# Weight staging reworked to half-chunk loads, with the temporary, rotary and conv scratch tiles re-budgeted in the two-layer encoder kernel

A Trainium2 kernel in Tile, reviewed for correctness before it was run.

## The reference

~~~python
import jax, jax.numpy as jnp
from jax import lax
import numpy as np
D_MODEL = 1024
BATCH = 1
SEQ = 512
DEPTH = 2
HEAD_DIM = 64
ATTN_WIDTH = D_MODEL // 2
CONV_WIDTH = D_MODEL - ATTN_WIDTH
N_ATTN_HEADS = ATTN_WIDTH // HEAD_DIM
N_CONV_GROUPS = CONV_WIDTH // HEAD_DIM
IN_PROJ_WIDTH = 3 * ATTN_WIDTH + 3 * CONV_WIDTH
CONV_K = 3
ROPE_DIM = HEAD_DIM // 4
ROPE_THETA = 500000.0
DILATED_BRANCHES = ((128, 1), (512, 4), (2048, 16))
FFN_HIDDEN = ((8 * D_MODEL // 3 + 255) // 256) * 256
RMS_EPS = 1e-6
NEG_INF = -1e30
kernel_name = "hybrid_dilated_attn_shortconv_encoder"
def rms_norm(x, g):
    xf = x.astype(jnp.float32)
    y = xf * lax.rsqrt(jnp.mean(xf * xf, axis=-1, keepdims=True) + RMS_EPS)
    return (y * g.astype(jnp.float32)).astype(x.dtype)
def rotary_tables(positions):
    inv_freq = ROPE_THETA ** (-jnp.arange(0, ROPE_DIM, 2, dtype=jnp.float32) / ROPE_DIM)
    ang = positions.astype(jnp.float32)[..., None] * inv_freq
    return jnp.cos(ang)[:, None], jnp.sin(ang)[:, None]
def apply_partial_rotary(t, cos, sin):
    tf = t.astype(jnp.float32)
    half = ROPE_DIM // 2
    t1 = tf[..., :half]
    t2 = tf[..., half:ROPE_DIM]
    out = jnp.concatenate([t1 * cos - t2 * sin, t2 * cos + t1 * sin, tf[..., ROPE_DIM:]], axis=-1)
    return out.astype(t.dtype)
def banded_attention(q, k, v, half):
    L, dh = q.shape[-2], q.shape[-1]
    lead = q.shape[:-2]
    nb = -(-L // half)
    lp = nb * half
    pad_q = [(0, 0)] * len(lead) + [(0, lp - L), (0, 0)]
    pad_kv = [(0, 0)] * len(lead) + [(half, lp - L + half), (0, 0)]
    qb = jnp.pad(q, pad_q).reshape(*lead, nb, half, dh).astype(jnp.float32)
    def windows(t):
        tb = jnp.pad(t, pad_kv).reshape(*lead, nb + 2, half, dh).astype(jnp.float32)
        return jnp.concatenate([tb[..., :-2, :, :], tb[..., 1:-1, :, :], tb[..., 2:, :, :]], axis=-2)
    kw = windows(k)
    vw = windows(v)
    s = jnp.einsum('...nqd,...nkd->...nqk', qb, kw) * (dh ** -0.5)
    qi = jnp.arange(nb)[:, None] * half + jnp.arange(half)[None, :]
    ki = jnp.arange(nb)[:, None] * half + jnp.arange(3 * half)[None, :] - half
    valid = (jnp.abs(qi[:, :, None] - ki[:, None, :]) <= half) & ((ki >= 0) & (ki < L))[:, None, :]
    s = jnp.where(valid, s, NEG_INF)
    lse = jax.nn.logsumexp(s, axis=-1)
    p = jnp.exp(s - lse[..., None])
    o = jnp.einsum('...nqk,...nkd->...nqd', p, vw)
    o = o.reshape(*lead, lp, dh)[..., :L, :]
    lse = lse.reshape(*lead, lp)[..., :L]
    return o, lse
def dilated_mixture_attention(q, k, v):
    b, h, s, dh = q.shape
    outs, lses = [], []
    for window, dil in DILATED_BRANCHES:
        L = s // dil
        half = window // (2 * dil)
        def by_residue(t):
            return t.reshape(b, h, L, dil, dh).swapaxes(2, 3)
        o, lse = banded_attention(by_residue(q), by_residue(k), by_residue(v), half)
        outs.append(o.swapaxes(2, 3).reshape(b, h, s, dh))
        lses.append(lse.swapaxes(2, 3).reshape(b, h, s))
    w = jax.nn.softmax(jnp.stack(lses, axis=0), axis=0)
    o = jnp.sum(w[..., None] * jnp.stack(outs, axis=0), axis=0)
    return o.astype(q.dtype)
def short_conv(u, w):
    c = u.shape[-1]
    return lax.conv_general_dilated(
        u, w.reshape(CONV_K, 1, c).astype(u.dtype), window_strides=(1,),
        padding=[(CONV_K // 2, CONV_K // 2)], dimension_numbers=('NWC', 'WIO', 'NWC'),
        feature_group_count=c)
def setup_inputs(seed: int = 0) -> dict:
    key = jax.random.key(seed)
    ks = jax.random.split(key, 16)
    f32 = jnp.float32
    def gain(k, shape):
        return 1.0 + 0.02 * jax.random.normal(k, shape, f32)
    x = jax.random.normal(ks[0], (BATCH, SEQ, D_MODEL), f32)
    offsets = jax.random.randint(ks[1], (BATCH, 1), 0, 1024, dtype=jnp.int32)
    positions = (jnp.arange(SEQ, dtype=jnp.int32)[None, :] + offsets).astype(jnp.int32)
    return {
        "x": x,
        "positions": positions,
        "pre_mix_norm": gain(ks[2], (DEPTH, D_MODEL)),
        "w_in": jax.random.normal(ks[3], (DEPTH, D_MODEL, IN_PROJ_WIDTH), f32) * D_MODEL ** -0.5,
        "conv_w": jax.random.normal(ks[4], (DEPTH, CONV_K, CONV_WIDTH), f32) * CONV_K ** -0.5,
        "attn_out_norm": gain(ks[5], (DEPTH, ATTN_WIDTH)),
        "conv_out_norm": gain(ks[6], (DEPTH, CONV_WIDTH)),
        "w_out": jax.random.normal(ks[7], (DEPTH, D_MODEL, D_MODEL), f32) * D_MODEL ** -0.5,
        "post_mix_norm": gain(ks[8], (DEPTH, D_MODEL)),
        "pre_ffn_norm": gain(ks[9], (DEPTH, D_MODEL)),
        "w_gate_up": jax.random.normal(ks[10], (DEPTH, D_MODEL, 2 * FFN_HIDDEN), f32) * D_MODEL ** -0.5,
        "w_down": jax.random.normal(ks[11], (DEPTH, FFN_HIDDEN, D_MODEL), f32) * FFN_HIDDEN ** -0.5,
        "post_ffn_norm": gain(ks[12], (DEPTH, D_MODEL)),
    }
def reference(x, positions, pre_mix_norm, w_in, conv_w, attn_out_norm, conv_out_norm,
              w_out, post_mix_norm, pre_ffn_norm, w_gate_up, w_down, post_ffn_norm):
    b, s, _ = x.shape
    cos, sin = rotary_tables(positions)
    split_points = np.cumsum([ATTN_WIDTH] * 3 + [CONV_WIDTH] * 2).tolist()
    def heads(t):
        return t.reshape(b, s, N_ATTN_HEADS, HEAD_DIM).transpose(0, 2, 1, 3)
    for l in range(DEPTH):
        h = rms_norm(x, pre_mix_norm[l])
        proj = jnp.einsum('bsd,de->bse', h, w_in[l])
        q, k, v, conv_u, gate_b, gate_c = jnp.split(proj, split_points, axis=-1)
        q = apply_partial_rotary(heads(q), cos, sin)
        k = apply_partial_rotary(heads(k), cos, sin)
        attn = dilated_mixture_attention(q, k, heads(v))
        attn = attn.transpose(0, 2, 1, 3).reshape(b, s, ATTN_WIDTH)
        conv_y = gate_b * short_conv(gate_c * conv_u, conv_w[l])
        merged = jnp.concatenate([rms_norm(attn, attn_out_norm[l]),
                                  rms_norm(conv_y, conv_out_norm[l])], axis=-1)
        mix = jnp.einsum('bse,ed->bsd', merged, w_out[l])
        x = x + rms_norm(mix, post_mix_norm[l])
        h = rms_norm(x, pre_ffn_norm[l])
        g, u = jnp.split(jnp.einsum('bsd,df->bsf', h, w_gate_up[l]), 2, axis=-1)
        f = jnp.einsum('bsf,fd->bsd', jax.nn.silu(g) * u, w_down[l])
        x = x + rms_norm(f, post_ffn_norm[l])
    return x
_drawn_inputs = setup_inputs
def setup_inputs(seed=0):
    import zlib
    import numpy as np
    out = dict(_drawn_inputs(seed))
    spreads = {}
    factors = {'attn_out_norm': 3.064, 'conv_out_norm': 3.359, 'post_ffn_norm': 3.426}
    for name, (base, spread) in spreads.items():
        noise = np.random.default_rng([zlib.crc32(name.encode()), seed]).standard_normal(out[name].shape)
        drawn = base * np.exp(spread * noise) if base else spread * noise
        out[name] = __import__('jax').numpy.asarray(drawn.astype(out[name].dtype))
    for name, factor in factors.items():
        out[name] = (out[name] * factor).astype(out[name].dtype)
    return out
~~~

## The kernel before

This version deadlocked:

~~~text
DeadlockException: Deadlock detected!
Tile gain_548_2362 (needed by I-2363, InstDMACopy from kernel.py::80) is waiting for a slot of tag 'gain' of pool 'sb' (bufs=2); all of that tag's slots are held by gain_428_1890, gain_429_1892.
Tile u_299_1323 (needed by I-1324, InstTensorCopy from kernel.py::422) is waiting for a slot of tag 'u' of pool 'sb' (bufs=1); all of that tag's slots are held by u_252_1145.
Tile acc_301_1326 (needed by I-1334, InstMatmult from kernel.py::123) is waiting for a slot of tag 'acc' of pool 'ps' (bufs=4); all of that tag's slots are held by acc_211_974, acc_253_1147, acc_254_1148, acc_300_1325.
Tile wh_323_1417 (needed by I-1419, InstTensorCopy from kernel.py::113) is waiting for a slot of tag 'wh' of pool 'sb' (bufs=4); all of that tag's slots are held by wh_236_1066, wh_255_1149, wh_282_1249, wh_302_1327.
Tile raw_371_1603 (needed by I-1604, InstDMACopy from kernel.py::67) is waiting for a slot of tag 'raw' of pool 'sb' (bufs=2); all of that tag's slots are held by raw_281_1247, raw_322_1415.
If the tiles on a line above must be live at the same time, raise bufs= for their tag or give some of them another tag.
  line 644, in kernel: with tile.TileContext(nc, schedule_with_timeline_sim=True) as tc:
~~~

~~~python
from contextlib import ExitStack
import numpy as np
import concourse.bass as bass
import concourse.tile as tile
from concourse import mybir
from concourse._compat import with_exitstack
from concourse.masks import make_identity
F32 = mybir.dt.float32
F32R = mybir.dt.float32r
I32 = mybir.dt.int32
AF = mybir.ActivationFunctionType
ALU = mybir.AluOpType
PSUM = bass.MemoryType.PSUM
P = 128
S = 512
D = 1024
DEPTH = 2
NT = S // P
KT = D // P
FFN = 2816
MT = FFN // P
NCHUNK = 49
EPS = 1e-6
MAGIC = 12582912.0
C_ATT, C_CNV, C_TAP = 0, 4, 8
RAW_AHEAD, LOOK, WBUFS = 1, 3, 4
POOL_CHUNKS = (2, 16, 17, 18, 48)
NDIRECT = 6
PACE = (1, 1, 2)
def _pi_parts():
    two_pi = 2.0 * np.pi
    parts = []
    rest = two_pi
    for _ in range(2):
        m, e = np.frexp(rest)
        p = np.ldexp(np.floor(np.ldexp(m, 11)), int(e) - 11)
        parts.append(float(p))
        rest -= p
    parts.append(float(np.float32(rest)))
    return parts
@with_exitstack
def encoder(ctx: ExitStack, tc: tile.TileContext, x, pos, freqs, mask, cols, rows, w, out):
    nc = tc.nc
    cpool = ctx.enter_context(tc.tile_pool(name="cpool", bufs=1))
    sb = ctx.enter_context(tc.tile_pool(name="sb", bufs=1))
    ps = ctx.enter_context(tc.tile_pool(name="ps", bufs=1, space=PSUM))
    uid = [0]
    def nm(base):
        uid[0] += 1
        return f"{base}_{uid[0]}"
    def big(shape, dt=F32):
        return sb.tile(shape, dt, tag="big", bufs=12, name=nm("big"))
    def tmp(shape, dt=F32):
        return sb.tile(shape, dt, tag="tmp", bufs=4, name=nm("tmp"))
    def mid(shape, dt=F32):
        return sb.tile(shape, dt, tag="mid", bufs=3, name=nm("mid"))
    def small(n, dt=F32):
        return sb.tile([P, n], dt, tag="small", bufs=24, name=nm("small"))
    def bank(tag):
        return ps.tile([P, 512], F32, tag=tag, bufs={"acc": 4, "att": 3, "pv": 1}[tag], name=nm(tag))
    x_sb = []
    raws = {}
    def load_raw(c, pieces=1):
        raws[c] = sb.tile([P, 2048], F32, tag="raw", bufs=RAW_AHEAD + 1, name=nm("raw"))
        n = 2048 // pieces
        for i in range(pieces):
            nc.sync.dma_start(raws[c][:, i * n:i * n + n], w[c][:, i * n:i * n + n])
            yield
    tc.keep_in_program_order(nc.scalar.preload_act_table_set("natural_log_exp_and_others"))
    g0_row = sb.tile([1, D], F32, tag="gain", bufs=2, name="g0_row")
    nc.scalar.dma_start(g0_row, rows[0, 0:1])
    loads = [load_raw(0, 2), load_raw(1, 2)]
    for t in range(NT):
        xt = cpool.tile([P, D], F32, tag=f"x{t}", name=f"x{t}")
        nc.sync.dma_start(xt, x[t * P:(t + 1) * P, :])
        x_sb.append(xt)
        next(loads[t // 2])
    def load_row(l, i):
        g = sb.tile([P, D], F32, tag="gain", bufs=2, name=nm("gain"))
        nc.scalar.dma_start(g, rows[l, i].partition_broadcast(P))
        return g
    ident = cpool.tile([P, P], F32, tag="ident", name="ident")
    make_identity(nc, ident)
    col_sb = cpool.tile([P, DEPTH, 20], F32, tag="cols", name="col_sb")
    nc.scalar.dma_start(col_sb, cols)
    pos_sb = cpool.tile([P, NT], I32, tag="pos", name="pos_sb")
    nc.scalar.dma_start(pos_sb, pos)
    frq_sb = cpool.tile([P, 8], F32, tag="frq", name="frq_sb")
    nc.scalar.dma_start(frq_sb, freqs.partition_broadcast(P))
    mask_sb = cpool.tile([P, 896], F32, tag="mask", name="mask_sb")
    nc.scalar.dma_start(mask_sb, mask)
    eps_sb = cpool.tile([P, 1], F32, tag="eps", name="eps_sb")
    nc.gpsimd.memset(eps_sb, EPS)
    ones = cpool.tile([P, 2], F32, tag="ones", name="ones")
    nc.gpsimd.memset(ones, 1.0)
    one_row = cpool.tile([1, P], F32, tag="one_row", name="one_row")
    nc.gpsimd.memset(one_row, 1.0)
    gain0 = [bank("att") for _ in range(2)]
    def spread_gain():
        for f in range(2):
            nc.tensor.matmul(gain0[f], one_row, g0_row[:, f * 512:f * 512 + 512], start=True, stop=True)
    halves = {}
    def split_half(i):
        if i >= 2 * DEPTH * NCHUNK or i in halves:
            return
        n = i // 2
        for c in range(n, min(n + RAW_AHEAD, DEPTH * NCHUNK - 1) + 1):
            if c not in raws:
                next(load_raw(c))
        src = raws[n][:, (i % 2) * 1024:(i % 2) * 1024 + 1024]
        hi = sb.tile([P, 1024], F32R, tag="wh", bufs=WBUFS, name=nm("wh"))
        lo = sb.tile([P, 1024], F32R, tag="wl", bufs=WBUFS, name=nm("wl"))
        nc.scalar.copy(hi, src)
        (nc.gpsimd if n % NCHUNK in POOL_CHUNKS else nc.vector).tensor_sub(lo, src, hi.bitcast(F32))
        halves[i] = (hi, lo)
    def take(n, h, keep=None):
        i = 2 * n + h
        keep = i if keep is None else keep
        for k in range(i, min(i + LOOK, keep + WBUFS - 1) + 1):
            split_half(k)
        return halves[i]
    def mm3(o, sh, sl, mh, ml, start, stop):
        nc.tensor.matmul(o, sh, mh, start=start, stop=False)
        nc.tensor.matmul(o, sh, ml, start=False, stop=False)
        nc.tensor.matmul(o, sl, mh, start=False, stop=stop)
    def mean_part(s, n):
        u = small(1)
        v = small(1)
        nc.vector.tensor_scalar(u, s, 1.0 / n, EPS, op0=ALU.mult, op1=ALU.add)
        nc.vector.tensor_scalar(v, u, -0.5, None, op0=ALU.mult)
        return u, v
    def rsqrt_mean(s, n, k=1, part=None):
        v = small(k)
        y = small(k)
        t = small(k)
        u0, v0 = (eps_sb, -0.5 * EPS) if part is None else part
        nc.scalar.activation(y, s, AF.Ln, scale=1.0 / n, bias=u0)
        nc.vector.tensor_scalar(v, s, -0.5 / n, v0, op0=ALU.mult, op1=ALU.add)
        nc.scalar.activation(y, y, AF.Exp, scale=-0.5)
        r = small(k)
        if k == 1:
            nc.vector.scalar_tensor_tensor(t, y, v, y, op0=ALU.mult, op1=ALU.mult)
        else:
            nc.vector.tensor_mul(t, y, y)
            nc.vector.tensor_mul(t, t, v)
        nc.vector.scalar_tensor_tensor(r, t, 1.5, y, op0=ALU.add, op1=ALU.mult)
        return r
    def log_table():
        tc.keep_in_program_order(nc.scalar.preload_act_table_set("natural_log_exp_and_others"))
    def new_hT():
        return [[big([P, 4, S], F32R) for _ in range(2)] for _ in range(2)]
    def normed(t, gain):
        h = mid([P, D])
        ss = small(1)
        nc.scalar.activation(h, x_sb[t], AF.Square, accum_out=ss)
        r = rsqrt_mean(ss, D)
        if isinstance(gain, list):
            for f in range(2):
                c = slice(f * 512, f * 512 + 512)
                nc.vector.scalar_tensor_tensor(h[:, c], x_sb[t][:, c], r, gain[f], op0=ALU.mult, op1=ALU.mult)
        else:
            nc.vector.scalar_tensor_tensor(h, x_sb[t], r, gain, op0=ALU.mult, op1=ALU.mult)
        return h
    def transposed(t, h, hT, tag):
        for g in range(2):
            b = bank(tag)
            for k in range(4):
                nc.tensor.transpose(b[:, k * P:(k + 1) * P], h[:, (4 * g + k) * P:(4 * g + k + 1) * P], ident)
            b4 = b.rearrange("p (k t) -> p k t", k=4)
            hi = hT[0][g][:, :, t * P:(t + 1) * P]
            lo = hT[1][g][:, :, t * P:(t + 1) * P]
            nc.scalar.copy(hi, b4)
            nc.vector.tensor_sub(lo, b4, hi.bitcast(F32))
    def pair_part(n, accs, hT, c0, c1, step=None, keep=None):
        for kt in range(KT):
            hi, lo = take(n, kt // 4, keep)
            for m in range(2):
                b = (kt % 4) * 256 + m * P
                mm3(accs[m][:, c0:c1], hi[:, b:b + P], lo[:, b:b + P], hT[0][kt // 4][:, kt % 4, c0:c1],
                    hT[1][kt // 4][:, kt % 4, c0:c1], kt == 0, kt == KT - 1)
            if step is not None:
                step()
    def pair_full(n, hT, step=None):
        accs = [bank("acc"), bank("acc")]
        pair_part(n, accs, hT, 0, S, step)
        return accs
    def rotary_values():
        posf = small(NT)
        nc.vector.tensor_copy(posf, pos_sb)
        ang = cpool.tile([P, NT, 8], F32, tag="ang", name="ang")
        for t in range(NT):
            nc.vector.tensor_scalar(ang[:, t, :], frq_sb, posf[:, t:t + 1], None, op0=ALU.mult)
        a = ang.rearrange("p t f -> p (t f)")
        k = small(32)
        kc = small(32)
        nc.vector.tensor_scalar(k, a, float(1.0 / (2 * np.pi)), MAGIC, op0=ALU.mult, op1=ALU.add)
        nc.vector.tensor_scalar(k, k, -MAGIC, None, op0=ALU.add)
        nc.vector.tensor_scalar(kc, k, 1.0 / 2048.0, MAGIC, op0=ALU.mult, op1=ALU.add)
        nc.vector.tensor_scalar(kc, kc, -MAGIC, 2048.0, op0=ALU.add, op1=ALU.mult)
        nc.vector.tensor_sub(k, k, kc)
        parts = _pi_parts()
        for c in parts:
            for kk in (kc, k):
                nc.vector.scalar_tensor_tensor(a, kk, -c, a, op0=ALU.mult, op1=ALU.add)
        nc.vector.tensor_scalar(k, a, float(1.0 / (2 * np.pi)), MAGIC, op0=ALU.mult, op1=ALU.add)
        nc.vector.tensor_scalar(k, k, -MAGIC, None, op0=ALU.add)
        for c in parts:
            nc.vector.scalar_tensor_tensor(a, k, -c, a, op0=ALU.mult, op1=ALU.add)
        lim = 3.1415925
        nc.vector.tensor_scalar(a, a, lim, -lim, op0=ALU.min, op1=ALU.max)
        sn = cpool.tile([P, NT, 8], F32, tag="sn", name="sn")
        cs = cpool.tile([P, NT, 8], F32, tag="cs", name="cs")
        nc.scalar.activation(sn, ang, AF.Sin)
        nc.vector.scalar_tensor_tensor(a, a, -1.0, a, op0=ALU.mult, op1=ALU.max)
        nc.vector.tensor_scalar(a, a, -1.0, float(np.pi / 2), op0=ALU.mult, op1=ALU.add)
        nc.scalar.activation(cs, ang, AF.Sin)
        return cs, sn
    def rotary_tables(cs, sn):
        tabs = []
        for which in range(2):
            nat = mid([P, NT, P])
            nc.gpsimd.memset(nat, 1.0 - which)
            src = sn if which else cs
            for hd in range(2):
                lo8 = nat[:, :, hd * 64:hd * 64 + 8]
                hi8 = nat[:, :, hd * 64 + 8:hd * 64 + 16]
                if which:
                    nc.vector.tensor_scalar(lo8, src, -1.0, None, op0=ALU.mult)
                else:
                    nc.vector.tensor_copy(lo8, src)
                nc.vector.tensor_copy(hi8, src)
            b = bank("att")
            for t in range(NT):
                nc.tensor.transpose(b[:, t * P:(t + 1) * P], nat[:, t, :], ident)
            tab = cpool.tile([P, S], F32, tag=f"rot{which}", name=f"rot{which}")
            nc.scalar.copy(tab, b)
            tabs.append(tab)
        return tabs
    SWAP = [(i + 8) % 16 if i < 16 else i for i in range(32)]
    def rope_split(accs, tabs, qk):
        rot = [tmp([P, S]) for _ in range(2)]
        swp = [tmp([P, S]) for _ in range(2)]
        for i in range(2):
            nc.vector.tensor_mul(rot[i], accs[i], tabs[0])
            yield
            nc.vector.stream_shuffle(swp[i], accs[i], SWAP)
            yield
        for i in range(2):
            nc.vector.tensor_mul(swp[i], swp[i], tabs[1])
            yield
            nc.vector.tensor_add(rot[i], rot[i], swp[i])
            nc.scalar.copy(qk[:, 2 * i, :], rot[i])
            yield
            nc.vector.tensor_sub(qk[:, 2 * i + 1, :], rot[i], qk[:, 2 * i, :].bitcast(F32))
            yield
    def finish_merged(src, idx, gcol, merged, kt, sq):
        hi = merged[kt // 2][:, kt % 2, 0, :]
        lo = merged[kt // 2][:, kt % 2, 1, :]
        nc.scalar.activation(hi, src, AF.Copy, scale=gcol)
        nc.vector.scalar_tensor_tensor(lo, src, gcol, hi.bitcast(F32), op0=ALU.mult, op1=ALU.subtract)
        if idx == 0:
            nc.scalar.activation(sq, src, AF.Square)
        else:
            t = tmp([P, S])
            nc.scalar.activation(t, src, AF.Square)
            nc.gpsimd.tensor_add(sq, sq, t)
    background = []
    def run_background(n=None):
        while background and n != 0:
            try:
                next(background[0])
                n = None if n is None else n - 1
            except StopIteration:
                background.pop(0)
    def attention(l, qks, V, merged, sq):
        state = {"tail": None}
        def scores(pair, qt, hd):
            r = slice(hd * 64, hd * 64 + 64)
            qk = qks[pair]
            q0 = qt * P
            sc = bank("att")
            mm3(sc, qk[r, 0, q0:q0 + P], qk[r, 1, q0:q0 + P], qk[r, 2, :], qk[r, 3, :], True, True)
            sm = tmp([P, S])
            mx = small(1)
            off = 384 - P * qt
            nc.vector.tensor_tensor_reduce(sm, sc, mask_sb[:, off:off + S], 1.0, -3e38,
                                           op0=ALU.add, op1=ALU.max, accum_out=mx)
            neg = small(1)
            nc.vector.tensor_scalar(neg, mx, -0.125, None, op0=ALU.mult)
            den = small(1)
            nc.scalar.activation(sm, sm, AF.Exp, bias=neg, scale=0.125, accum_out=den)
            rden = small(1)
            nc.vector.reciprocal(rden, den)
            nc.vector.tensor_scalar(sm, sm, rden, None, op0=ALU.mult)
            return sm
        def turned(sm, dst):
            tp = bank("att")
            for k in range(NT):
                nc.tensor.transpose(tp[:, k * P:(k + 1) * P], sm[:, k * P:(k + 1) * P], ident)
            nc.scalar.copy(dst, tp.rearrange("p (k q) -> p k q", k=NT))
        def weighted(pair, half, PT, o):
            for k in range(NT):
                for hd in range(2):
                    hc = (2 * pair + hd) * 64
                    nc.tensor.matmul(o[hd * 64:hd * 64 + 64, half * 256:half * 256 + 256],
                                     V[:, k, hc:hc + 64], PT[hd][:, k, :], start=k == 0, stop=k == NT - 1)
            if half == 1:
                finish_merged(o, pair, col_sb[:, l, C_ATT + pair:C_ATT + pair + 1], merged, pair, sq)
        waiting = []
        o = None
        for pair in range(4):
            for half in range(2):
                PT = None
                for qi in range(2):
                    for hd in range(2):
                        sm = scores(pair, 2 * half + qi, hd)
                        yield
                        if len(waiting) >= 1:
                            waiting.pop(0)()
                            yield
                        if PT is None:
                            PT = [mid([P, NT, 2 * P]) for _ in range(2)]
                            if half == 0:
                                o = bank("pv")
                        def stage(sm=sm, dst=PT[hd][:, :, qi * P:(qi + 1) * P], last=qi == 1 and hd == 1,
                                  a=(pair, half, PT, o)):
                            turned(sm, dst)
                            if last:
                                state["tail"] = a
                        waiting.append(stage)
                        if state["tail"] is not None and not (qi == 0 and hd == 0):
                            weighted(*state["tail"])
                            state["tail"] = None
                            yield
        while waiting:
            waiting.pop(0)()
            yield
        weighted(*state["tail"])
    def conv_tile(i, u, b, c, merged, l, sq):
        tap = col_sb[:, l, C_TAP + 3 * i:C_TAP + 3 * i + 3]
        z = tmp([P, S])
        nc.vector.tensor_mul(z, c, u)
        yield
        y = tmp([P, S])
        nc.vector.tensor_scalar(y, z, tap[:, 1:2], None, op0=ALU.mult)
        yield
        nc.vector.scalar_tensor_tensor(y[:, 1:], z[:, :S - 1], tap[:, 0:1], y[:, 1:], op0=ALU.mult, op1=ALU.add)
        yield
        nc.vector.scalar_tensor_tensor(y[:, :S - 1], z[:, 1:], tap[:, 2:3], y[:, :S - 1], op0=ALU.mult, op1=ALU.add)
        yield
        nc.vector.tensor_mul(y, y, b)
        yield
        finish_merged(y, i, col_sb[:, l, C_CNV + i:C_CNV + i + 1], merged, 4 + i, sq)
    def row_scales(sq, tag):
        b = bank(tag)
        for t in range(NT):
            nc.tensor.matmul(b[:, 2 * t:2 * t + 2], sq[:, t * P:(t + 1) * P], ones, start=True, stop=True)
        s = small(8)
        nc.vector.tensor_copy(s, b[:, 0:8])
        return rsqrt_mean(s, 512, 8)
    def in_proj_attention(l, hT, h, tables):
        base = l * NCHUNK
        V = big([P, NT, S])
        accs = [None] * NT
        def values(t, g):
            if accs[t] is None:
                accs[t] = bank("acc")
            for kt in range(4 * g, 4 * g + 4):
                hi, lo = take(base + g, (kt % 4) // 2, 2 * base if t < NT - 1 else None)
                c = (kt % 2) * 512
                mm3(accs[t], hT[0][g][:, kt % 4, t * P:(t + 1) * P], hT[1][g][:, kt % 4, t * P:(t + 1) * P],
                    hi[:, c:c + 512], lo[:, c:c + 512], kt == 0, kt == KT - 1)
            if g == 1:
                nc.scalar.copy(V[:, t, :], accs[t])
        if h[0] is not None:
            order = ["T0", (0, 0), "T1", (1, 0), (0, 1), (1, 1), "T2", (2, 0), (2, 1), "T3", (3, 0), (3, 1)]
        else:
            order = [(0, 0), (0, 1), "T2", (1, 0), (1, 1), "T3", (2, 0), (2, 1), (3, 0), (3, 1)]
        for o in order:
            if isinstance(o, str):
                transposed(int(o[1]), h[int(o[1])], hT, "acc")
            else:
                values(*o)
        if tables is None:
            tables = rotary_tables(*rotary_values())
            log_table()
        qks = [None] * 4
        merged = [None] * 4
        sq_a = sb.tile([P, S], F32, tag="sqa", bufs=1, name=nm("sqa"))
        sq_c = sb.tile([P, S], F32, tag="sqc", bufs=1, name=nm("sqc"))
        att = attention(l, qks, V, merged, sq_a)
        count = [0]
        def advance():
            for _ in range(PACE[count[0] % len(PACE)]):
                next(att, None)
            run_background(2)
            count[0] += 1
        for j in range(4):
            if j == 1:
                merged[0:2] = [big([P, 2, 2, S], F32R) for _ in range(2)]
            seen = [0]
            def step():
                seen[0] += 1
                if j > 1 or (j == 1 and seen[0] > 6):
                    advance()
                elif j == 1:
                    run_background(2)
            accs = pair_full(base + 2 + j, hT, step)
            qk = big([P, 4, S], F32R)
            background.append(rope_split(accs, tables, qk))
            qks[j] = qk
        merged[2:4] = [big([P, 2, 2, S], F32R) for _ in range(2)]
        kinds = ["u", "c", "b"] * 4
        held = {}
        for n in range(6):
            accs = pair_full(base + 6 + n, hT, advance)
            for m in range(2):
                i, kind = divmod(2 * n + m, 3)
                kind = "ucb"[kind]
                if kind == "u":
                    t = sb.tile([P, S], F32, tag="u", bufs=1, name=nm("u"))
                    nc.scalar.copy(t, accs[m])
                    held["u", i] = t
                else:
                    held[kind, i] = accs[m]
                if kind == "b":
                    background.append(conv_tile(i, held["u", i], held["b", i], held["c", i], merged, l, sq_c))
        for _ in att:
            pass
        run_background()
        return merged, sq_a, sq_c, tables
    def out_proj(l, merged, sq_a, sq_c):
        base = l * NCHUNK + 12
        gpost = load_row(l, 1)
        gffn = load_row(l, 2)
        mix = [big([P, 2, D]) for _ in range(2)]
        ssq = [small(2) for _ in range(NT)]
        part0 = [None] * NT
        hT = None
        hs = [None] * NT
        def part(t, f, which, tag):
            acc = bank(tag)
            for k in range(4):
                kt = 4 * which + k
                hi, lo = take(base + 2 * f + which, k // 2, 2 * (base + 2 * f + (which if f == 0 else 0)) if t < NT - 1 else None)
                c = (k % 2) * 512
                st = merged[kt // 2]
                mm3(acc, st[:, kt % 2, 0, t * P:(t + 1) * P], st[:, kt % 2, 1, t * P:(t + 1) * P],
                    hi[:, c:c + 512], lo[:, c:c + 512], k == 0, k == 3)
            return acc
        a = [part(0, 0, 0, "acc"), part(1, 0, 0, "acc")]
        rs_a = row_scales(sq_a, "att")
        a += [part(t, 0, 0, "acc") for t in (2, 3)]
        rs_c = row_scales(sq_c, "att")
        def evac(t, f, a, c):
            m = mix[t // 2][:, t % 2, f * 512:f * 512 + 512]
            nc.scalar.activation(m, a, AF.Copy, scale=rs_a[:, 2 * t:2 * t + 1])
            nc.vector.scalar_tensor_tensor(m, c, rs_c[:, 2 * t:2 * t + 1], m, op0=ALU.mult, op1=ALU.add)
            j = tmp([P, S])
            nc.scalar.activation(j, m, AF.Square, accum_out=ssq[t][:, f:f + 1])
            nc.gpsimd.tensor_mul(m, m, gpost[:, f * 512:f * 512 + 512])
        for t in range(NT):
            evac(t, 0, a[t], part(t, 0, 1, "att"))
            part0[t] = mean_part(ssq[t][:, 0:1], D)
        hT = new_hT()
        for t in range(NT):
            a = part(t, 1, 0, "att")
            c = part(t, 1, 1, "att")
            if t >= 2:
                transposed(t - 2, hs[t - 2], hT, "acc")
            evac(t, 1, a, c)
            r = rsqrt_mean(ssq[t][:, 1:2], D, part=part0[t])
            nc.vector.scalar_tensor_tensor(x_sb[t], mix[t // 2][:, t % 2, :], r, x_sb[t],
                                           op0=ALU.mult, op1=ALU.add)
            hs[t] = normed(t, gffn)
        return hT, hs
    def feed_forward(l, hT, hs):
        base = l * NCHUNK + 16
        gpost = load_row(l, 3)
        gnext = load_row(l + 1, 0) if l + 1 < DEPTH else None
        acth = [None] * (MT // 2)
        stage = {}
        def act_dst(m):
            if acth[m // 2] is None:
                acth[m // 2] = big([P, 2, 2, S], F32R)
            return acth[m // 2][:, m % 2, 0, :], acth[m // 2][:, m % 2, 1, :]
        def split(m, src):
            hi, lo = act_dst(m)
            nc.scalar.copy(hi, src)
            nc.vector.tensor_sub(lo, src, hi.bitcast(F32))
        def gated(m, accs):
            sg = tmp([P, S])
            nc.scalar.activation(sg, accs[0], AF.Silu)
            if m < NDIRECT:
                nc.vector.tensor_mul(sg, accs[1], sg)
                split(m, sg)
            else:
                q, i = divmod(m - NDIRECT, 4)
                if i == 0:
                    stage[q] = big([P, 4, S])
                nc.vector.tensor_mul(stage[q][:, i, :], accs[1], sg)
        g0 = [bank("acc"), bank("acc")]
        g1 = [bank("acc"), bank("acc")]
        pair_part(base, g0, hT, 0, 256, keep=2 * base)
        transposed(2, hs[2], hT, "att")
        pair_part(base + 1, g1, hT, 0, 256, keep=2 * base)
        transposed(3, hs[3], hT, "att")
        pair_part(base, g0, hT, 256, 512)
        gated(0, g0)
        pair_part(base + 1, g1, hT, 256, 512)
        gated(1, g1)
        for m in range(2, MT):
            gated(m, pair_full(base + m, hT))
        dbase = l * NCHUNK + 38
        fx = [None, None]
        ssq = [small(2) for _ in range(NT)]
        part0 = [None] * NT
        hT = None
        hs = [None] * NT
        done = set()
        def down(f, m, t, acc, keep=None):
            if m >= NDIRECT and m not in done:
                q, i = divmod(m - NDIRECT, 4)
                split(m, stage[q][:, i, :])
            done.add(m)
            u = f * MT + m
            wh, wl = take(dbase + u // 4, (u % 4) // 2, keep)
            c = (u % 2) * 512
            hi, lo = act_dst(m)
            mm3(acc, hi[:, t * P:(t + 1) * P], lo[:, t * P:(t + 1) * P], wh[:, c:c + 512], wl[:, c:c + 512],
                m == 0, m == MT - 1)
        def evac(f, t, acc):
            j = tmp([P, S])
            nc.scalar.activation(j, acc, AF.Square, accum_out=ssq[t][:, f:f + 1])
            nc.vector.tensor_mul(fx[f][:, t, :], acc, gpost[:, f * 512:f * 512 + 512])
        log_table()
        for f in range(2):
            accs = [bank("acc") for _ in range(NT)] if f == 0 else [bank(g) for g in ("att", "att", "att", "pv")]
            fx[f] = big([P, NT, 512])
            tail = 4 if f == 0 else 8
            for m in range(MT - tail):
                if f == 0:
                    for k in range(m, min(m + 4, MT)):
                        if k >= NDIRECT and k not in done:
                            q, i = divmod(k - NDIRECT, 4)
                            split(k, stage[q][:, i, :])
                            done.add(k)
                for t in range(NT):
                    down(f, m, t, accs[t])
            if f == 1 and gnext is not None:
                hT = new_hT()
            for t in range(NT):
                for m in range(MT - tail, MT):
                    down(f, m, t, accs[t], 2 * dbase + (f * MT + MT - tail) // 2 if t < NT - 1 else None)
                if f == 1 and gnext is not None and t >= 2:
                    transposed(t - 2, hs[t - 2], hT, "acc")
                    hs[t - 2] = None
                evac(f, t, accs[t])
                if f == 0:
                    part0[t] = mean_part(ssq[t][:, 0:1], D)
                else:
                    r = rsqrt_mean(ssq[t][:, 1:2], D, part=part0[t])
                    for g in range(2):
                        xs = x_sb[t][:, g * 512:g * 512 + 512]
                        nc.vector.scalar_tensor_tensor(xs, fx[g][:, t, :], r, xs, op0=ALU.mult, op1=ALU.add)
                    if gnext is not None:
                        hs[t] = normed(t, gnext)
                    else:
                        nc.scalar.dma_start(out[t * P:(t + 1) * P, :], x_sb[t])
        return hT, hs
    with tc.manual_schedule(engines={mybir.EngineType.PE}):
        spread_gain()
        for i in range(LOOK):
            split_half(i)
        hs = [normed(t, gain0) for t in range(NT)]
        hT = new_hT()
        tables = None
        for l in range(DEPTH):
            merged, sq_a, sq_c, tables = in_proj_attention(l, hT, hs, tables)
            hT, hs = out_proj(l, merged, sq_a, sq_c)
            hT, hs = feed_forward(l, hT, hs)
def _weight_chunks(w_in, w_out, w_gate_up, w_down):
    out = np.empty((DEPTH * NCHUNK, P, 2048), np.float32)
    n = 0
    for l in range(DEPTH):
        wi = w_in[l].reshape(KT, P, 3072)
        def two(a, b):
            c = np.stack([wi[:, :, a:a + P], wi[:, :, b:b + P]], axis=2)
            return c.transpose(1, 0, 2, 3).reshape(P, 2048)
        chunks = []
        for c in range(2):
            chunks.append(wi[4 * c:4 * c + 4, :, 1024:1536].transpose(1, 0, 2).reshape(P, 2048))
        for j in range(4):
            chunks.append(two(j * P, 512 + j * P))
        order = []
        for i in range(4):
            order += [1536 + i * P, 2560 + i * P, 2048 + i * P]
        for k in range(6):
            chunks.append(two(order[2 * k], order[2 * k + 1]))
        wo = w_out[l].reshape(2, 4, P, 2, 512)
        for f in range(2):
            for c in range(2):
                chunks.append(wo[c, :, :, f, :].transpose(1, 0, 2).reshape(P, 2048))
        wg = w_gate_up[l].reshape(KT, P, 2, MT, P)
        for m in range(MT):
            chunks.append(wg[:, :, :, m, :].transpose(1, 0, 2, 3).reshape(P, 2048))
        wd = w_down[l].reshape(MT, P, 2, 512).transpose(2, 0, 1, 3).reshape(2 * MT, P, 512)
        for c in range(11):
            chunks.append(wd[4 * c:4 * c + 4].transpose(1, 0, 2).reshape(P, 2048))
        for c in chunks:
            out[n] = c
            n += 1
    return out
def _columns(attn_out_norm, conv_out_norm, conv_w):
    out = np.empty((P, DEPTH, 20), np.float32)
    for l in range(DEPTH):
        out[:, l, C_ATT:C_ATT + 4] = attn_out_norm[l].reshape(4, P).T
        out[:, l, C_CNV:C_CNV + 4] = conv_out_norm[l].reshape(4, P).T
        out[:, l, C_TAP:C_TAP + 12] = conv_w[l].reshape(3, 4, P).transpose(2, 1, 0).reshape(P, 12)
    return out
def _mask_table():
    d = np.arange(896)[None, :] - 384 - np.arange(P)[:, None]
    a = np.abs(d)
    c = (a <= 64).astype(int) + ((a <= 256) & (d % 4 == 0)) + (d % 16 == 0)
    t = np.full(d.shape, -1e30)
    t[c > 0] = 8.0 * np.log(c[c > 0])
    return t.astype(np.float32)
def kernel(**inputs):
    import concourse.bacc as _bacc
    from concourse.bass_utils import run_bass_kernel_spmd as _run
    a = {k: np.ascontiguousarray(np.asarray(v)) for k, v in inputs.items()}
    arrays = {
        "in_x": a["x"].reshape(S, D),
        "in_pos": np.ascontiguousarray(a["positions"].reshape(NT, P).T),
        "in_freqs": np.power(np.float32(500000.0), -np.arange(0, 16, 2, dtype=np.float32) / np.float32(16)),
        "in_mask": _mask_table(),
        "in_cols": _columns(a["attn_out_norm"], a["conv_out_norm"], a["conv_w"]),
        "in_rows": np.stack([a["pre_mix_norm"], a["post_mix_norm"], a["pre_ffn_norm"], a["post_ffn_norm"]], axis=1),
        "in_w": _weight_chunks(a["w_in"], a["w_out"], a["w_gate_up"], a["w_down"]),
    }
    nc = _bacc.Bacc("TRN2", target_bir_lowering=False, num_devices=1)
    args = [nc.dram_tensor(k, v.shape, mybir.dt.from_np(v.dtype), kind="ExternalInput").ap() for k, v in arrays.items()]
    args.append(nc.dram_tensor("out_0_dram", (S, D), F32, kind="ExternalOutput").ap())
    with tile.TileContext(nc, schedule_with_timeline_sim=True) as tc:
        encoder(tc, *args)
    r = _run(nc, [arrays], core_ids=[0])
    return r.results[0]["out_0_dram"].reshape(1, S, D)
~~~

## The change

The change sets out to clear the slot deadlock of the earlier version without using more SBUF. The conv branch's `u` tile gets a second slot, so a new `u` can be evacuated while the previous one still waits for its conv tile. The rotary generator now works on one accumulator at a time with two temporaries, and `tmp` grows to five slots. Space is won back by staging raw weights in 4 KiB halves, three deep, and by taking `one_row` from the `tmp` tag.

~~~diff
--- before.py
+++ after.py
@@ -22,9 +22,9 @@
 NCHUNK = 49
 EPS = 1e-6
 MAGIC = 12582912.0
 C_ATT, C_CNV, C_TAP = 0, 4, 8
-RAW_AHEAD, LOOK, WBUFS = 1, 3, 4
+RAW_AHEAD, LOOK, WBUFS = 2, 3, 4
 POOL_CHUNKS = (2, 16, 17, 18, 48)
 NDIRECT = 6
 PACE = (1, 1, 2)
 def _pi_parts():
@@ -50,32 +50,29 @@
         return f"{base}_{uid[0]}"
     def big(shape, dt=F32):
         return sb.tile(shape, dt, tag="big", bufs=12, name=nm("big"))
     def tmp(shape, dt=F32):
-        return sb.tile(shape, dt, tag="tmp", bufs=4, name=nm("tmp"))
+        return sb.tile(shape, dt, tag="tmp", bufs=5, name=nm("tmp"))
     def mid(shape, dt=F32):
         return sb.tile(shape, dt, tag="mid", bufs=3, name=nm("mid"))
     def small(n, dt=F32):
         return sb.tile([P, n], dt, tag="small", bufs=24, name=nm("small"))
     def bank(tag):
         return ps.tile([P, 512], F32, tag=tag, bufs={"acc": 4, "att": 3, "pv": 1}[tag], name=nm(tag))
     x_sb = []
     raws = {}
-    def load_raw(c, pieces=1):
-        raws[c] = sb.tile([P, 2048], F32, tag="raw", bufs=RAW_AHEAD + 1, name=nm("raw"))
-        n = 2048 // pieces
-        for i in range(pieces):
-            nc.sync.dma_start(raws[c][:, i * n:i * n + n], w[c][:, i * n:i * n + n])
-            yield
+    def load_raw(i):
+        raws[i] = sb.tile([P, 1024], F32, tag="raw", bufs=RAW_AHEAD + 1, name=nm("raw"))
+        nc.sync.dma_start(raws[i], w[i // 2][:, (i % 2) * 1024:(i % 2) * 1024 + 1024])
     tc.keep_in_program_order(nc.scalar.preload_act_table_set("natural_log_exp_and_others"))
     g0_row = sb.tile([1, D], F32, tag="gain", bufs=2, name="g0_row")
     nc.scalar.dma_start(g0_row, rows[0, 0:1])
-    loads = [load_raw(0, 2), load_raw(1, 2)]
     for t in range(NT):
         xt = cpool.tile([P, D], F32, tag=f"x{t}", name=f"x{t}")
         nc.sync.dma_start(xt, x[t * P:(t + 1) * P, :])
         x_sb.append(xt)
-        next(loads[t // 2])
+        if t < RAW_AHEAD + 1:
+            load_raw(t)
     def load_row(l, i):
         g = sb.tile([P, D], F32, tag="gain", bufs=2, name=nm("gain"))
         nc.scalar.dma_start(g, rows[l, i].partition_broadcast(P))
         return g
@@ -92,9 +89,9 @@
     eps_sb = cpool.tile([P, 1], F32, tag="eps", name="eps_sb")
     nc.gpsimd.memset(eps_sb, EPS)
     ones = cpool.tile([P, 2], F32, tag="ones", name="ones")
     nc.gpsimd.memset(ones, 1.0)
-    one_row = cpool.tile([1, P], F32, tag="one_row", name="one_row")
+    one_row = tmp([1, P])
     nc.gpsimd.memset(one_row, 1.0)
     gain0 = [bank("att") for _ in range(2)]
     def spread_gain():
         for f in range(2):
@@ -102,17 +99,16 @@
     halves = {}
     def split_half(i):
         if i >= 2 * DEPTH * NCHUNK or i in halves:
             return
-        n = i // 2
-        for c in range(n, min(n + RAW_AHEAD, DEPTH * NCHUNK - 1) + 1):
-            if c not in raws:
-                next(load_raw(c))
-        src = raws[n][:, (i % 2) * 1024:(i % 2) * 1024 + 1024]
+        for k in range(i, min(i + RAW_AHEAD, 2 * DEPTH * NCHUNK - 1) + 1):
+            if k not in raws:
+                load_raw(k)
         hi = sb.tile([P, 1024], F32R, tag="wh", bufs=WBUFS, name=nm("wh"))
         lo = sb.tile([P, 1024], F32R, tag="wl", bufs=WBUFS, name=nm("wl"))
-        nc.scalar.copy(hi, src)
-        (nc.gpsimd if n % NCHUNK in POOL_CHUNKS else nc.vector).tensor_sub(lo, src, hi.bitcast(F32))
+        nc.scalar.copy(hi, raws[i])
+        on_pool = (i // 2) % NCHUNK in POOL_CHUNKS
+        (nc.gpsimd if on_pool else nc.vector).tensor_sub(lo, raws[i], hi.bitcast(F32))
         halves[i] = (hi, lo)
     def take(n, h, keep=None):
         i = 2 * n + h
         keep = i if keep is None else keep
@@ -237,22 +233,21 @@
             tabs.append(tab)
         return tabs
     SWAP = [(i + 8) % 16 if i < 16 else i for i in range(32)]
     def rope_split(accs, tabs, qk):
-        rot = [tmp([P, S]) for _ in range(2)]
-        swp = [tmp([P, S]) for _ in range(2)]
         for i in range(2):
-            nc.vector.tensor_mul(rot[i], accs[i], tabs[0])
+            rot = tmp([P, S])
+            swp = tmp([P, S])
+            nc.vector.tensor_mul(rot, accs[i], tabs[0])
             yield
-            nc.vector.stream_shuffle(swp[i], accs[i], SWAP)
+            nc.vector.stream_shuffle(swp, accs[i], SWAP)
             yield
-        for i in range(2):
-            nc.vector.tensor_mul(swp[i], swp[i], tabs[1])
+            nc.vector.tensor_mul(swp, swp, tabs[1])
             yield
-            nc.vector.tensor_add(rot[i], rot[i], swp[i])
-            nc.scalar.copy(qk[:, 2 * i, :], rot[i])
+            nc.vector.tensor_add(rot, rot, swp)
+            nc.scalar.copy(qk[:, 2 * i, :], rot)
             yield
-            nc.vector.tensor_sub(qk[:, 2 * i + 1, :], rot[i], qk[:, 2 * i, :].bitcast(F32))
+            nc.vector.tensor_sub(qk[:, 2 * i + 1, :], rot, qk[:, 2 * i, :].bitcast(F32))
             yield
     def finish_merged(src, idx, gcol, merged, kt, sq):
         hi = merged[kt // 2][:, kt % 2, 0, :]
         lo = merged[kt // 2][:, kt % 2, 1, :]
@@ -417,9 +412,9 @@
             for m in range(2):
                 i, kind = divmod(2 * n + m, 3)
                 kind = "ucb"[kind]
                 if kind == "u":
-                    t = sb.tile([P, S], F32, tag="u", bufs=1, name=nm("u"))
+                    t = sb.tile([P, S], F32, tag="u", bufs=2, name=nm("u"))
                     nc.scalar.copy(t, accs[m])
                     held["u", i] = t
                 else:
                     held[kind, i] = accs[m]
~~~

## The check

The check is the build for the chip, then a run in the instruction-level simulator with its race detector on. The run must end, and the outputs must be finite and agree with the reference within bounds. The ways it can end:

A. it passes
B. a data race: two accesses to the same memory (SBUF, PSUM or DRAM) that nothing orders, a PSUM bank conflict among them
C. a semaphore race: a wait that different increments can meet, or an increment or clear that is not ordered with a wait and can change what the wait sees
D. deadlock or hang: instructions wait on each other for ever, whether the build finds the cycle, the simulator stops, or the run times out
E. NaN or inf turns up in an output or on the way
F. wrong values: finite, but they differ from the reference by more than the check allows
G. a read of memory that was never written or still holds another tile's data, or an access out of bounds
H. the build refuses the kernel: no space, an operand or instruction that the hardware rules do not allow, or a check of the builder such as low-precision accumulation
I. the chip stops the program with an error

## The review, before the run

**Old cycle.** `u` was copied at the end of n=1 while the first `u` was unread until `conv_tile(0)` ran in n=2. The second `u` accumulator therefore stayed in PSUM and the second `acc` of n=2 had no slot. PE follows code order, so the next scores stalled. Their `sm` precedes conv's `z` in the `tmp` tag, which closes the cycle.

The test for each tag is the number of tiles live in code order at every first write. If it never exceeds `bufs`, the earliest unissued instruction can always go.

**`u`, bufs=2.** The third is written after n=3, and `conv_tile(0)` and `conv_tile(1)` read theirs in n=2 and n=3. The fourth is written after n=4, with only the third still live. The peak is 2.

**`acc`, bufs=4.**
- Rotary yields 10 times and each `advance` consumes 2, so its pair is free by the fifth of eight steps. Old pair plus new pair is 4.
- Conv phase: n=1 holds c0 plus two. n=2 holds c0, b0, c1, b1. n=3 holds c1, b1, u2, c2. n=4 holds three. n=5 holds c2, b2, c3, b3.
- Each conv tile yields 5 times, so it finishes within its phase of 16.

**`tmp`, bufs=5.** Attention peaks at two `sm`, or one `sm` plus the square in `finish_merged`. The background generator holds `rot` and `swp`, or `z` and `y`, or `y` and a square. The peak is 4. `one_row` dies after `spread_gain`.

**`raw`, bufs=3.** `split_half(i)` loads up to i+2 while i and i+1 are live, which is exactly 3. The prologue loads halves 0 to 2. The slice `w[i // 2][:, (i % 2) * 1024 ...]` matches the old half indexing.

**`wh`/`wl`, bufs=4.** `take` stops at `keep + WBUFS - 1`. Values, output projection, the split first FFN pairs and the down tails (halves 9 and 10, then 18 to 21) each need at most 4. With `keep=None` the displaced half has had its last use.

**`big`, bufs=12.** Gate/up: hT 4, direct acth 3, stage 4, total 11. Down: 11 acth plus the last stage is 12, then 11 plus `fx[0]` is 12. The first 14 m of f=1 free seven acth before `fx[1]` and the new hT are written.

**`mid`, bufs=3.** This is the least trusted place. The opening `hs = [normed(t, gain0) ...]` wants four. The fourth waits for `transposed(0)`, the first PE work after `spread_gain`, which needs neither the fourth tile nor anything after it. Elsewhere the peak is 3 (two old PT and one new). The previous build got past this point and the order is unchanged.

**Other tags.** `att` and `pv` fit. `gain` has at most two live rows. `small` peaks at 15 of 24.

**Space.** `raw` gives back 4096 bytes per partition, `tmp` and `u` take 2048 each, and `one_row` gives back 512. By my sum the total is about 210.6 kB, against the roughly 208 KiB (212,992 bytes) usable that the Trainium skill's "SBUF — State Buffer" page gives.

**Races and PSUM.** Tile orders the conflicting accesses in this kernel, and no manual semaphores exist. `weighted` interleaves its two groups on different quadrants. Later starts in a bank clear only written-bits of finished groups. Each vector instruction has at most one PSUM tensor input.

**Rotary rewrite.** Per i the sequence is still multiply, shuffle, multiply, add, hi copy, lo subtract. `accs[1]` is simply read later. `qks[0]` is complete by step 6 of j=1, before `attention` starts at step 7.

**Uninitialised reads.** All temporaries are fully written: `y` by the centre tap before the edge taps, and `one_row` by memset over its whole [1, P].

**Numerics.** The mask weights log(count)·8 times 0.125 reproduce the three-branch mixture. The hi/lo triple product is unchanged. The Newton step is correct for `v = -u/2`. The sine table is zero outside the rotated rows, so extra shuffling is harmless. The remaining doubt is that the earlier version never reached execution.

Chances: A 80, B 1, C 1, D 7, E 1, F 4, G 1, H 4, I 1.

Forecast: A

## The result

The version passed the check.

## Why

The earlier build's report decides which place was riskiest.

**Conv `u` tiles.** In code order, u0 is copied after n=0, and `background.append(conv_tile(...))` queues tile 0 after n=1. The u1 copy follows at once. Only then, inside n=2, does `nc.vector.tensor_mul(z, c, u)` read u0 and free it. With `bufs=1` the waiter (u1) precedes the instruction that frees its slot.

The numbering fits: u_252, then acc_253 and acc_254, then u_299, then acc_300 and acc_301. In the report acc_301 waits while acc_254, the u1 accumulator, is still held. PE runs in code order, so the attention scores behind that matmul stall, and their `sm` tiles precede `z` in the `tmp` tag. That last link is read from the code; the report has no `tmp` line.

With `tag="u", bufs=2` the u1 copy needs nothing later. u2 comes after n=3, when u0 has been read; u3 comes after n=4, when u1 has been read.

**`acc`, four banks.** Live at the first writes: c0, b0, c1, b1 in n=2; c1, b1, u2, c2 in n=3; c2, b2, c3, b3 in n=5. The u accumulators of earlier pairs are absent because their copies can now run. A conv tile has five yields and `run_background(2)` runs eight times per pair, so each finishes in time.

**Rotary generator.** It still yields ten times. In j=1 two items run per step, so `qks[0]` is complete after step 5, and attention starts at step 7 (`seen[0] > 6`). One item per step would give six of ten, and `scores` would be emitted before all of `qk` was written (not run). `accs[1]` is now read as late as item 7, in the fourth step, but the next pair uses the other two banks. The generator holds two temporaries instead of four, so with two from attention the count is 4 of 5.

**Raw halves.** `split_half(i)` loads through i+2 while i and i+1 are live, which is three tiles in `RAW_AHEAD + 1` slots. The load `w[i // 2][:, (i % 2) * 1024 ...]` takes the same columns the old slice took. A wrong half here would have given finite wrong values (not run).

**Space.** By the declared sizes, with small tiles padded, the total is 210,592 bytes per partition. The Trainium skill's "SBUF — State Buffer" page gives about 208 KiB usable, which is 212,992 bytes. The same sum for the old version with only a second `u` slot is 213,152, and for the new version with two whole-chunk `raw` tiles 214,688; both are over (not run). The smaller `raw` tiles are what pay for the new slots.

**`mid`.** Four `normed` tiles are requested of three slots. The fourth waits for `transposed(0)`, which needs nothing from it. The earlier build ran through the same order and stuck later, in the conv phase.

**`big` in the input projection.** Thirteen tiles are named: four hT, V, four qk, four merged. Slots are taken at first write. `merged[0]` is first written after the last read of qk0, and `merged[1]` after the last reads of qk0, qk1 and qk2, so the live count stays within 12.

**Not settled.** Several edits came together, so the pass does not show which were necessary. By the count above, the fifth `tmp` slot is margin. The size of the numerical margin is not shown.

## On a chip

The Trainium skill's "ScalarE: Activation LUTs" page measures `exp` up to 165 ULP off, and this kernel uses Exp, Ln, Sin and Silu. The Newton step in `rsqrt_mean` repairs only the Ln/Exp reciprocal root, so the softmax, rotary and Silu values rest on the tables. How closely F32R products on the chip match the simulator is not shown.

## The review in hindsight

The forecast was right. The deciding step was placing each `u` write against the conv tile that frees the older one: "`conv_tile(0)` and `conv_tile(1)` read theirs in n=2 and n=3". The `acc` count per n then closed the other half of the reported cycle, and the byte sum closed the question of space. Naming `mid` as the weakest place was fair, since its demand exceeds `bufs`. The review settled it by dependency and by the earlier build's progress, not by the count.

There is one real gap. The `big` paragraph starts at gate/up and leaves out the input projection, where thirteen tiles are named for twelve slots. That count closes, because `merged[0]` is first written after the last read of qk0, and `merged[1]` after the last reads of qk0, qk1 and qk2. The stated test, live tiles at each first write, should have been applied there too.

## What to carry to other kernels

When a tile's last reader sits in a deferred generator, list each new write of its tag against the moment that generator actually emits the read. In the earlier build a one-slot `u` whose reader came one pair too late kept the next u accumulator in its PSUM bank and stopped the build. When a generator is rewritten, recount its yields against the steps that drive it and against the first consumer of its result. When slots are added in a nearly full SBUF, redo the byte sum per partition, because one added 2 KiB slot can cross the limit.
